# A change to a kernel

A Trainium2 kernel in Tile for eight cores. Each change is traced through the code before it is run; then its result is given, and at the end why.

## The inputs

From the reference program:

~~~python
D_MODEL = 1024
BATCH = 1
SEQ = 256
DEPTH = 2
CTX_LEN = 256
GRID_W = 64
ROPE_BASE = 10000.0
EPS = 1e-6
Q_BLOCK = 128
MLA_HEADS = 8
MLA_Q_RANK = 256
MLA_KV_RANK = 128
MLA_NOPE = 64
MLA_ROPE = 32
MLA_V = 64
MLA_QK = MLA_NOPE + MLA_ROPE
CONV_CH = 512
CONV_W = 31
GQA_HEADS = 8
GQA_KV_HEADS = 2
GQA_HD = 64
N_BRANCH = 3
IN_SIZES = (MLA_Q_RANK, MLA_KV_RANK, MLA_ROPE, 2 * CONV_CH, GQA_HEADS * GQA_HD, GQA_KV_HEADS * GQA_HD, GQA_KV_HEADS * GQA_HD, N_BRANCH * D_MODEL)
D_IN = MLA_Q_RANK + MLA_KV_RANK + MLA_ROPE + 2 * CONV_CH + GQA_HEADS * GQA_HD + 2 * GQA_KV_HEADS * GQA_HD + N_BRANCH * D_MODEL
N_EXPERTS = 16
N_GROUPS = 4
EXPERTS_PER_GROUP = N_EXPERTS // N_GROUPS
TOP_K = 2
D_EXPERT = 512
kernel_name = "hybrid_mla_conformer_gqa_moe_dit"
_drawn_inputs = setup_float32
def setup_float32(seed: int = 0) -> dict:
    key = jax.random.key(0)
    ks = jax.random.split(key, 32)
    cnt = [0]
    def nrm(shape, scale):
        k = ks[cnt[0]]
        cnt[0] += 1
        return scale * jax.random.normal(k, shape, jnp.float32)
    def gain(shape):
        return 1.0 + nrm(shape, 0.02)
    L, D, E, F = DEPTH, D_MODEL, N_EXPERTS, D_EXPERT
    return {
        'x': nrm((BATCH, SEQ, D), 1.0),
        'c': nrm((BATCH, D), 1.0),
        'ctx': nrm((BATCH, CTX_LEN, D), 1.0),
        'c_ctx': nrm((D,), 1.0),
        'w_mod': nrm((L, D, 6 * D), 0.5 * D ** -0.5),
        'b_mod': nrm((L, 6 * D), 0.02),
        'norm1_g': gain((L, D)),
        'norm2_g': gain((L, D)),
        'w_in': nrm((L, D, D_IN), D ** -0.5),
        'mla_q_norm': gain((L, MLA_Q_RANK)),
        'mla_kv_norm': gain((L, MLA_KV_RANK)),
        'mla_w_uq': nrm((L, MLA_Q_RANK, MLA_HEADS * MLA_QK), MLA_Q_RANK ** -0.5),
        'mla_w_ukv': nrm((L, MLA_KV_RANK, MLA_HEADS * (MLA_NOPE + MLA_V)), MLA_KV_RANK ** -0.5),
        'mla_q_gain': gain((L, MLA_QK)),
        'mla_k_gain': gain((L, MLA_QK)),
        'mla_w_o': nrm((L, MLA_HEADS * MLA_V, D), (MLA_HEADS * MLA_V) ** -0.5),
        'conv_w': nrm((L, CONV_W, CONV_CH), CONV_W ** -0.5),
        'conv_b': nrm((L, CONV_CH), 0.02),
        'conv_ln_g': gain((L, CONV_CH)),
        'conv_ln_b': nrm((L, CONV_CH), 0.02),
        'conv_w_o': nrm((L, CONV_CH, D), CONV_CH ** -0.5),
        'gqa_q_gain': gain((L, GQA_HD)),
        'gqa_k_gain': gain((L, GQA_HD)),
        'gqa_w_o': nrm((L, GQA_HEADS * GQA_HD, D), (GQA_HEADS * GQA_HD) ** -0.5),
        'w_out': nrm((L, D, D), D ** -0.5),
        'router_w': nrm((D, E), D ** -0.5),
        'router_bias': nrm((E,), 0.01),
        'moe_w_gate': nrm((L, E, D, F), D ** -0.5),
        'moe_w_up': nrm((L, E, D, F), D ** -0.5),
        'moe_w_down': nrm((L, E, F, D), F ** -0.5),
    }
def setup_float32(seed=0):
    import zlib
    import numpy as np
    out = dict(_drawn_inputs(seed))
    spreads = {}
    factors = {'norm1_g': 8.0,
     'mla_q_norm': 8.0,
     'mla_kv_norm': 4.573,
     'mla_q_gain': 8.0,
     'mla_k_gain': 8.0,
     'conv_b': 10.697,
     'conv_ln_g': 3.034,
     'conv_ln_b': 4.478,
     'gqa_q_gain': 8.0,
     'gqa_k_gain': 8.0}
    for name, (base, spread) in spreads.items():
        noise = np.random.default_rng([zlib.crc32(name.encode()), seed]).standard_normal(out[name].shape)
        drawn = base * np.exp(spread * noise) if base else spread * noise
        out[name] = __import__('jax').numpy.asarray(drawn.astype(out[name].dtype))
    for name, factor in factors.items():
        out[name] = (out[name] * factor).astype(out[name].dtype)
    return out
def setup_inputs():
    return {k: jnp.asarray(v).astype(jnp.bfloat16) for k, v in setup_float32(0).items()}
~~~

## The kernel

This version passes the check below. Parts that the changes do not touch are left out, as marked.

~~~python
import numpy as np
import concourse.bass as bass
from concourse import mybir
CORES = ("core_a", "core_b", "hbm")
BF = mybir.dt.bfloat16
HF = mybir.dt.float16
F32 = mybir.dt.float32
ACT = mybir.ActivationFunctionType
ALU = mybir.AluOpType
AX = mybir.AxisListType
EPS = 1e-6
GROUPS = [list(range(8))]
# ... lines 13 to 60 left out
def _consts():
    i = np.arange(128)
    ident = np.eye(128)
    onesd = np.full((128, 128), 1 / 1024)
# ... lines 65 to 87 left out
    lnsel = np.zeros((16, 128), np.float32)
# ... lines 89 to 92 left out
def kernel(tc, ins, outs):
# ... lines 94 to 102 left out
    d_ln = nc.inline_tensor(c_ln, name="const_ln")
    from contextlib import ExitStack
    es = ExitStack()
    with es:
        cst = es.enter_context(tc.sbuf_pool(name="cst", bufs=1))
        wts = es.enter_context(tc.sbuf_pool(name="wts", bufs=1))
        act = es.enter_context(tc.sbuf_pool(name="act", bufs=1))
        tmp = es.enter_context(tc.sbuf_pool(name="tmp", bufs=2))
        psm = es.enter_context(tc.psum_pool(name="psm", bufs=5))
        pss = es.enter_context(tc.psum_pool(name="pss", bufs=3))
        def mm_tile(shape, name, dt=F32):
            return psm.tile(shape, dt, name=name, tag="mm")
        def st_tile(shape, name, dt=F32):
# ... lines 116 to 123 stand in the diff
                                  reason="throttle")
            wq.append(i)
            return i
        def ag(out, in_, pattern, stream=None):
# ... lines 128 to 137 left out
        rows_c = cst.tile([16, 128], BF, name="rows_c")
        nc.sync.dma_start(out=rows_c[0:8], in_=ins["c"][0].rearrange("(k p) -> k p", p=128))
        nc.sync.dma_start(out=rows_c[8:16], in_=ins["c_ctx"][:].rearrange("(k p) -> k p", p=128))
        cmat = cst.tile([128, c_all.shape[1]], F32, name="cmat")
        nc.sync.dma_start(out=cmat[:, 0:128], in_=d_all[:, 0:128])
        rows_a = cst.tile([128, 128], BF, name="rows_a")
        nc.vector.memset(rows_a[:], 0.0)
        nc.gpsimd.dma_start(out=rows_a[16:28], in_=ins["b_mod"][:, :].rearrange("l (k p) -> (l k) p", p=128))
        nc.gpsimd.dma_start(out=rows_a[28:44], in_=ins["norm1_g"][:, :].rearrange("l (k p) -> (l k) p", p=128))
        nc.gpsimd.dma_start(out=rows_a[44:60], in_=ins["norm2_g"][:, :].rearrange("l (k p) -> (l k) p", p=128))
        nc.gpsimd.dma_start(out=rows_a[60:64], in_=ins["mla_q_norm"][:, :].rearrange("l (k p) -> (l k) p", p=128))
        nc.gpsimd.dma_start(out=rows_a[64:66], in_=ins["mla_kv_norm"][:, :])
        identf = cmat[:, 0:128]
        ident_t = cst.tile([128, 128], BF, name="ident_t")
        nc.vector.tensor_copy(ident_t[:], identf)
        ident = ident_t[:]
        onesd = cmat[:, 128:256]
# ... lines 155 to 157 left out
        blkg = cmat[:, 640:768]
        fold = cmat[:, 768:896]
        blkp = cmat[0:64, 896:960]
        f2 = cmat[0:64, 960:1024]
# ... lines 162 to 170 stand in the diff
        nc.sync.dma_start(out=xown[0:32], in_=ins["x"][0, bass.ds(pid * 32, 32)])
        nc.sync.dma_start(out=xown[32:64], in_=ins["ctx"][0, bass.ds(pid * 32, 32)])
        xrows = []
        for j in range(4):
            t = tmp.tile([128, 1024], BF, name=f"xrow{j}", tag="f2k", bufs=6)
            nc.sync.dma_start(out=t[:], in_=ins[("x", "ctx")[j // 2]][0, (j % 2) * 128:(j % 2) * 128 + 128])
            xrows.append(t)
        rows_b = cst.tile([128, 128], BF, name="rows_b")
        nc.vector.memset(rows_b[:], 0.0)
        nc.gpsimd.dma_start(out=rows_b[0:62, 0:64], in_=ins["conv_w"][:, :, :].rearrange("l w c -> (l w) c"))
        nc.gpsimd.dma_start(out=rows_b[62:64, 0:64], in_=ins["conv_b"][:, :])
        nc.gpsimd.dma_start(out=rows_b[64:66, 0:64], in_=ins["conv_ln_g"][:, :])
        nc.gpsimd.dma_start(out=rows_b[66:68, 0:64], in_=ins["conv_ln_b"][:, :])
        nc.vector.tensor_copy(rows_b[0:68, 64:128], rows_b[0:68, 0:64])
        gm = cst.tile([4, 128], BF, name="gm")
        gg = cst.tile([4, 128], BF, name="gg")
        nc.gpsimd.dma_start(out=gm[0:2, 0:96], in_=ins["mla_q_gain"][:, :])
        nc.gpsimd.dma_start(out=gm[2:4, 0:96], in_=ins["mla_k_gain"][:, :])
        nc.gpsimd.dma_start(out=gg[0:2, 0:64], in_=ins["gqa_q_gain"][:, :])
        nc.gpsimd.dma_start(out=gg[2:4, 0:64], in_=ins["gqa_k_gain"][:, :])
        tmla = cst.tile([128, 512], F32, name="tmla")
        tgqa = cst.tile([128, 512], F32, name="tgqa")
        town = cst.tile([64, 64], F32, name="town")
        sel = cst.tile([16, 256], BF, name="sel")
# ... lines 195 to 201 stand in the diff
            w["lat"] = wts.tile([128, 8, 448], BF, name="wlat")
            w["gq"] = wts.tile([128, 8, 128], BF, name="wgq")
            w["gk"] = wts.tile([128, 8, 128], BF, name="wgk")
            w["gv"] = wts.tile([128, 8, 64], BF, name="wgv")
            w["gate"] = wts.tile([128, 8, 384], BF, name="wgate")
            w["uq"] = wts.tile([128, 2, 128], BF, name="wuq")
# ... lines 208 to 218 stand in the diff
            wload(w["cin"][:, :, 0:64], wi[:, :, bass.ds(pid * 64 + 416, 64)])
            wload(w["cin"][:, :, 64:128], wi[:, :, bass.ds(pid * 64 + 928, 64)])
            wload(w["gq"][:, :, 0:64], wi[:, :, bass.ds(pid * 64 + 1440, 64)])
            wload(w["gk"][:, :, 0:64], wi[:, :, bass.ds((pid // 4) * 64 + 1952, 64)])
            wload(w["gv"][:], wi[:, :, bass.ds((pid // 4) * 64 + 2080, 64)])
            if l == 0:
                nc.sync.dma_start(out=tgqa[:], in_=d_gqa[:, :])
# ... lines 226 to 231 stand in the diff
            wload(w["wo2"][64:128], ins["gqa_w_o"][l].rearrange("(r p) f -> p r f", p=64))
# ... lines 233 to 250 stand in the diff
                wload(w[:, 2 * j:2 * j + 2],
                      ins["w_out"][l].rearrange("(k p) f -> p k f", p=128)[:, 2 * j:2 * j + 2])
            return w
        def load_down(l):
            w = wts.tile([128, 8, 1024], BF, name="wd", tag="big")
            for e in range(2):
                for j in range(2):
                    wload(w[:, 4 * e + 2 * j:4 * e + 2 * j + 2],
                          ins["moe_w_down"][l, e].rearrange("(k p) f -> p k f", p=128)[:, 2 * j:2 * j + 2])
            return w
        def load_moe(l):
            w = {}
# ... lines 263 to 277 stand in the diff
        vc = cst.tile([128, 16], F32, name="vc")
        nc.vector.tensor_copy(vc[:], vc_ps[:])
        sil = cst.tile([128, 16], F32, name="sil")
        nc.vector.tensor_scalar(sil[:], vc[:], -80.0, None, op0=ALU.max)
        nc.scalar.activation(sil[:], sil[:], ACT.Exp, scale=-1.0)
        nc.vector.tensor_scalar(sil[:], sil[:], 1.0, None, op0=ALU.add)
        nc.vector.reciprocal(sil[:], sil[:])
        nc.vector.tensor_tensor(out=sil[:], in0=sil[:], in1=vc[:], op=ALU.mult)
        s_bf = cst.tile([128, 8, 4], BF, name="s_bf")
        silv = sil[:].rearrange("p (s k) -> p k s", s=2)
        nc.vector.tensor_copy(s_bf[:, :, 0:2], silv)
        nc.vector.tensor_tensor(out=s_bf[:, :, 2:4], in0=silv, in1=s_bf[:, :, 0:2], op=ALU.subtract)
        va_ps = st_tile([128, 128], "va_ps", BF)
        nc.tensor.transpose(va_ps[:], rows_a[:], ident)
        va = cst.tile([128, 128], F32, name="va")
        nc.vector.tensor_copy(va[:], va_ps[:])
        def mod_params(l, wmod):
            ps = st_tile([128, 6, 4], "mod_ps")
            for i in range(6):
                for k in range(8):
                    nc.tensor.matmul(ps[:, i], wmod[:, k, i * 128:(i + 1) * 128], s_bf[:, k],
                                     start=(k == 0), stop=(k == 7))
            mine = act.tile([128, 6, 2], F32, name=f"mod_mine{l}")
            nc.vector.tensor_copy(mine[:], ps[:, :, 0:2])
            nc.vector.tensor_tensor(out=mine[:], in0=mine[:], in1=ps[:, :, 2:4], op=ALU.add)
# ... lines 303 to 309 stand in the diff
            G1 = act.tile([128, 8, 2], F32, name=f"G1_{l}")
            for A, j, off in ((A1, 1, 28), (A2, 4, 44)):
                nc.vector.scalar_tensor_tensor(
                    out=A[:], in0=m[:, j], scalar=1.0,
# ... lines 314 to 350 stand in the diff
                    nc.tensor.transpose(op_[:, k], xn[:, (4 * h + k) * 128:(4 * h + k + 1) * 128], identf)
                if h == 0:
# ... lines 353 to 358 stand in the diff
        nc.vector.tensor_copy(vb[:, 62:128], vb_ps[:, 62:128])
        nc.vector.tensor_scalar(vb[:, 0:62], vb_ps[:, 0:62], 0.5, None, op0=ALU.mult)
        for half in range(2):
            nc.vector.tensor_copy(
                gm[:, 96:128].rearrange("p (a h j) -> p a h j", a=2, h=2)[:, :, half],
                gm[:, 64:96].rearrange("p (a h j) -> p a h j", a=2, h=2)[:, :, 1 - half])
            nc.vector.tensor_copy(
                gg[:, 64:128].rearrange("p (a h j) -> p a h j", a=2, h=2)[:, :, half],
                gg[:, 0:64].rearrange("p (a h j) -> p a h j", a=2, h=2)[:, :, 1 - half])
        gps = st_tile([128, 3, 4], "gps", BF)
        nc.tensor.transpose(gps[:, 0], gm[:], ident[0:4, 0:4])
        nc.tensor.transpose(gps[:, 1], gg[:], ident[0:4, 0:4])
        nc.tensor.transpose(gps[0:64, 2], gm[:, 64:128], ident[0:4, 0:4])
        gv_ = cst.tile([128, 3, 4], F32, name="gvec")
        nc.vector.tensor_scalar(gv_[:, 0, 0:2], gps[:, 0, 0:2], 96.0 ** -0.5, None, op0=ALU.mult)
        nc.vector.tensor_scalar(gv_[:, 1, 0:2], gps[:, 1, 0:2], 0.125, None, op0=ALU.mult)
        nc.vector.tensor_copy(gv_[:, 0:2, 2:4], gps[:, 0:2, 2:4])
        nc.vector.tensor_copy(gv_[0:64, 2], gps[0:64, 2])
        g_mq = lambda l: gv_[:, 0, l:l + 1]
        g_mk = lambda l: gv_[0:64, 0, 2 + l:3 + l]
# ... lines 379 to 427 stand in the diff
            nsq = 1 if last else 2
# ... lines 429 to 442 stand in the diff
            def proj(ps, w, ns=2):
# ... lines 444 to 449 stand in the diff
                for c in range(NP):
# ... lines 451 to 456 stand in the diff
            lst = st_tile([128, 3, 64], "lst")
            nc.tensor.matmul(lst[:, 0], ones256, lsq[:, 0], start=True, stop=False)
# ... lines 459 to 466 stand in the diff
                gain = va[:, 60 + 2 * l + b:61 + 2 * l + b] if b < 2 else va[:, 64 + l:65 + l]
                nc.vector.scalar_tensor_tensor(out=lat[:, b], in0=lps[:, b], scalar=gain, in1=lr[:, 0 if b < 2 else 1],
                                               op0=ALU.mult, op1=ALU.mult)
            pe1 = tmp.tile([64, 64], F32, name="pe1")
            nc.vector.scalar_tensor_tensor(out=pe1[:], in0=lps[0:64, 3], scalar=g_pe(l), in1=town[:], op0=ALU.mult, op1=ALU.mult)
            pe2 = tmp.tile([64, 64], F32, name="pe2")
            nc.vector.tensor_tensor(out=pe2[:], in0=pe1[:], in1=lrp[:], op=ALU.mult)
# ... lines 474 to 506 stand in the diff
            sg = tmp.tile([128, 256], F32, name="sg", tag="f1k", bufs=6)
            nc.scalar.activation(sg[0:64], cps[64:128, 0:256], ACT.Tanh, scale=0.5)
            if not last:
                nc.scalar.activation(sg[64:128], cps[64:128, 256:512], ACT.Tanh, scale=0.5)
            yp = act.tile([128, NP, 286], HF, name="yp", tag="yp")
            nc.vector.memset(yp[:], 0.0)
            yf = tmp.tile([128, 256], F32, name="yf", tag="f1k", bufs=6)
            for s_i in range(nsq):
                sl_ = slice(64 * s_i, 64 * s_i + 64)
                nc.vector.scalar_tensor_tensor(out=yf[sl_], in0=sg[sl_], scalar=1.0, in1=cps[0:64, 256 * s_i:256 * s_i + 256], op0=ALU.add, op1=ALU.mult)
            if NP == 2:
                split(yf[0:CP], yp[0:CP, 0, 15:271], yp[0:CP, 1, 15:271])
            else:
                nc.scalar.copy(yp[0:CP, 0, 15:271], yf[0:CP])
            tc.keep_in_program_order(nc.scalar.preload_act_table_set(LNEXP))
            def qk_norm(ps, n, P, blk, gain, tab, out, nm):
                sq = tmp.tile([128, 512], F32, name="qsq", tag="f2k", bufs=6)
                nc.scalar.activation(sq[0:P, 0:n], ps, ACT.Square)
                st = st_tile([128, 512], "qst")
                nc.tensor.matmul(st[0:P, 0:n], blk, sq[0:P, 0:n], start=True, stop=True)
                r = tmp.tile([128, 512], F32, name="qr", tag="f2k", bufs=6)
                nc.scalar.activation(r[0:P, 0:n], st[0:P, 0:n], ACT.Ln, bias=epsb[0:P, 0:1])
# ... lines 529 to 541 left out
            KG = act.tile([128, 512], WF, name="KG", tag="KG")
# ... lines 543 to 573 left out
                    nc.tensor.matmul(mqps[:], wa["uq"][:, k], lk(c, k, nsq), start=(c == 0 and k == 0), stop=(c == NP - 1 and k == 1))
# ... lines 575 to 580 left out
            if not last:
                diag = build_diag(0)
            cvps = mm_tile([128, 256], "cvps")
            for w in range(31):
                for c in range(NP):
                    nc.tensor.matmul(cvps[0:CP], diag[0:CP, w, 0:CP], yp[0:CP, c, w:w + 256],
                                     start=(w == 0 and c == 0), stop=(w == 30 and c == NP - 1))
            cy = tmp.tile([128, 512], F32, name="cy", tag="f2k", bufs=6)
            cyf = act.tile([128, 256], F32, name="cyf")
            nc.scalar.activation(cyf[0:CP], cvps[0:CP], ACT.Identity, bias=vb[0:CP, 62 + l:63 + l])
            nc.vector.tensor_copy(cy[0:CP, 0:256], cyf[0:CP])
            nc.vector.tensor_tensor(out=cy[0:CP, 256:512], in0=cyf[0:CP], in1=cyf[0:CP], op=ALU.mult)
            csp = st_tile([2, 512], "csp")
            nc.tensor.matmul(csp[:], statc[0:CP], cy[0:CP], start=True, stop=True)
            cst_sb = tmp.tile([2, 512], F32, name="cst_sb", tag="f2k", bufs=6)
            nc.vector.tensor_copy(cst_sb[:], csp[:])
            call_s = act.tile([16, 512], F32, name="call_s")
            ag(call_s[:], cst_sb[:], "R p f -> S (R p) f", stream="cst")
            osb = act.tile([128, NP, 512], HF, name="osb", tag="osb")
            for br, (Q, K, V) in enumerate(((QG, KG, VG), (QM, KM, VM))):
                p0 = 64 if br == 0 else 0
                ops_ = mm_tile([128, 512], "ops")
# ... lines 603 to 609 stand in the diff
                        nc.tensor.matmul(sps[:, 0:nk * 128], Q[:, q0:q0 + 128], K[:, k0 * 128:512], start=True, stop=True)
                        nm = tmp.tile([128, 1], F32, name="nm")
                        nc.vector.tensor_reduce(out=nm[:], in_=sps[:, 0:nk * 128], axis=AX.X, op=ALU.max, negate=True)
                        Pm = tmp.tile([128, 512], WF, name="Pm", tag="f2k", bufs=6)
                        sm = tmp.tile([128, 1], F32, name="sm")
                        nc.scalar.activation(Pm[:, 0:nk * 128], sps[:, 0:nk * 128], ACT.Exp, bias=nm[:, 0:1], accum_out=sm[:, 0:1])
                        rs = tmp.tile([128, 1], F32, name="rs")
                        nc.vector.reciprocal(rs[:], sm[:])
                        nc.vector.tensor_scalar(Pm[:, 0:nk * 128], Pm[:, 0:nk * 128], rs[:, 0:1], None, op0=ALU.mult)
                        tps = st_tile([128, 4, 128], "tps", WF)
                        for j in range(nk):
                            nc.tensor.transpose(tps[:, j], Pm[:, j * 128:(j + 1) * 128], idw)
                        nc.vector.tensor_copy(PT[:, 0:nk, qt * 128:(qt + 1) * 128], tps[:, 0:nk])
                    for j in range(nk):
                        nc.tensor.matmul(ops_[p0:p0 + 64, qs * 256:(qs + 1) * 256], V[:, k0 + j], PT[:, j], start=(j == 0), stop=(j == nk - 1))
                if NP == 2:
                    split(ops_[p0:p0 + 64], osb[p0:p0 + 64, 0], osb[p0:p0 + 64, 1])
                else:
                    nc.vector.tensor_copy(osb[p0:p0 + 64, 0, 0:NQ], ops_[p0:p0 + 64, 0:NQ])
            oall = act.tile([128, 8, NP, NQ], HF, name="oall", tag="oall")
            if last:
# ... lines 631 to 668 left out
            for r in range(8):
                for c in range(NP):
                    st, sp = (r == 0 and c == 0), (r == 7 and c == NP - 1)
                    nc.tensor.matmul(pa[:], wa["wo2"][0:64, r], oall[0:64, r, c], start=st, stop=sp)
                    nc.tensor.matmul(pb[:], wa["wo2"][64:128, r], oall[64:128, r, c], start=st, stop=sp)
            pc = [mm_tile([128, 256], f"pc{s}") for s in range(nsq)]
            for r in range(8):
                for c in range(NP):
                    for s in range(nsq):
                        nc.tensor.matmul(pc[s][:], wa["wco"][64 * s:64 * s + 64, r], call[64 * s:64 * s + 64, r, c],
                                         start=(r == 0 and c == 0), stop=(r == 7 and c == NP - 1))
            m0 = tmp.tile([128, 512], F32, name="m0", tag="f2k", bufs=6)
            m1 = tmp.tile([128, 512], F32, name="m1", tag="f2k", bufs=6)
            nc.vector.scalar_tensor_tensor(out=m0[:, 0:NQ], in0=gt[:, 0, 0:NQ], scalar=1.0, in1=pa[:], op0=ALU.add, op1=ALU.mult)
            nc.vector.scalar_tensor_tensor(out=m1[:, 0:NQ], in0=gt[:, 2, 0:NQ], scalar=1.0, in1=pb[:], op0=ALU.add, op1=ALU.mult)
            nc.vector.tensor_tensor(out=m0[:, 0:NQ], in0=m0[:, 0:NQ], in1=m1[:, 0:NQ], op=ALU.add)
            for s in range(nsq):
                nc.vector.scalar_tensor_tensor(out=m1[:, 256 * s:256 * s + 256], in0=gt[:, 1, 256 * s:256 * s + 256], scalar=1.0, in1=pc[s][:], op0=ALU.add, op1=ALU.mult)
            mg = tmp.tile([128, 512], WF, name="mg", tag="f2k", bufs=6)
            nc.vector.tensor_tensor(out=mg[:, 0:NQ], in0=m0[:, 0:NQ], in1=m1[:, 0:NQ], op=ALU.add)
            NT = 32 * nsq
            mown = act.tile([128, 8, 64], WF, name="mown", tag="mown")
            if last:
                a2a(mown[:, :, 0:32], mg[:, 0:256].rearrange("p (r t) -> p r t", r=8), "R p S t -> S p R t")
            else:
                a2a(mown[:].rearrange("p r (s t) -> p r s t", s=2), mg[:].rearrange("p (s r t) -> p s r t", s=2, r=8), "R p s S t -> S p R s t")
            tc.keep_in_program_order(nc.scalar.preload_act_table_set(LNEXP))
            wops = mm_tile([128, 8, NT], "wops")
            if NP == 2:
                mwp = tmp.tile([128, 2, 8, 64], HF, name="mwp", bufs=1)
                split(mown[:], mwp[:, 0], mwp[:, 1])
                mparts = [mwp[:, 0], mwp[:, 1]]
            else:
                mparts = [mown[:, :, 0:NT]]
            for dt in range(8):
                for c in range(NP):
                    for k in range(8):
                        nc.tensor.matmul(wops[:, dt], w_o[:, k, dt * 128:(dt + 1) * 128], mparts[c][:, k],
                                         start=(c == 0 and k == 0), stop=(c == NP - 1 and k == 7))
            def residual(ps, G, k0, k1):
                d = tmp.tile([128, 8, 64], F32, name="resd", tag="f2k", bufs=6)
                dv = d[:, k0:k1, 0:NT].rearrange("p k (s t) -> p k s t", s=nsq)
                nc.vector.tensor_tensor(out=dv, in0=ps.rearrange("p k (s t) -> p k s t", s=nsq),
                                        in1=G[:, k0:k1, 0:nsq].unsqueeze(3).broadcast_to([128, k1 - k0, nsq, 32]), op=ALU.mult)
                nc.vector.tensor_tensor(out=xT[:, k0:k1, 0:NT], in0=xT[:, k0:k1, 0:NT], in1=d[:, k0:k1, 0:NT], op=ALU.add)
            residual(wops[:], mods["G1"], 0, 8)
            wd = load_down(l)
            h2f, h2p = norm_mod(mods["A2"], mods["B2"], NT, 1)
            h2 = h2p[:, 0]
            h2all = act.tile([128, 8, 8, 64], HF, name="h2all", tag="hall")
            h2v = h2all[:].rearrange("p r k n -> p (r k n)")[:, 0:64 * NT].rearrange("p (r k n) -> p r k n", r=8, k=8)
            ag(h2v.rearrange("p r k n -> p r (k n)"), h2.rearrange("p k n -> p (k n)"), "R p f -> S p R f")
            rps = st_tile([64, 16], "rps")
# ... lines 722 to 728 left out
            T = rt[0:NT]
# ... lines 730 to 732 left out
            hi = T[:, 16:24].rearrange("p (g a) -> p g a", g=4)
            lo = T[:, 24:32].rearrange("p (g a) -> p g a", g=4)
# ... lines 735 to 765 left out
            if not last:
                wa = load_attn(1)
                diag = build_diag(1)
# ... lines 769 to 789 left out
            for half in range(2):
                ov = outT[:, half].rearrange("p k n -> p (k n)")[:, 0:4 * TN].rearrange("p (k n) -> p k n", k=4)
                for d4 in range(4):
                    dt = half * 4 + d4
                    po = mm_tile([128, TN], "po")
                    for ef in range(8):
                        nc.tensor.matmul(po[:], wd[:, ef, dt * 128:(dt + 1) * 128], he[:, ef, 0:TN], start=(ef == 0), stop=(ef == 7))
                    if d4 % 2 == 0:
                        nc.scalar.copy(ov[:, d4], po[:])
                    else:
                        nc.vector.tensor_copy(ov[:, d4], po[:])
                rc = act.tile([128, 8, 4, 64], HF, name=f"rc{half}", tag=("latall", "hall")[half])
                rv = rc[:].rearrange("p r k n -> p (r k n)")[:, 0:32 * NT].rearrange("p (r k n) -> p r k n", r=8, k=4)
                a2a(rv, ov.rearrange("p k (r n) -> p k r n", r=8), "R p k S n -> S p R k n", stream=f"moe{half}")
                sps_ = st_tile([128, 4, 64], "sumps")
                spv = sps_[:].rearrange("p k n -> p (k n)")[:, 0:4 * NT]
                for r in range(8):
                    nc.tensor.matmul(spv, ident, rv[:, r].rearrange("p k n -> p (k n)"), start=(r == 0), stop=(r == 7))
                residual(spv.rearrange("p (k n) -> p k n", k=4), mods["G2"], half * 4, half * 4 + 4)
            if not last:
                mods = mods_next
        xb = tmp.tile([128, 8, 32], BF, name="xb", tag="f1k", bufs=6)
        nc.vector.tensor_copy(xb[:], xT[:, :, 0:32])
# ... lines 813 to 819 stand in the diff
        nc.sync.dma_start(out=outs[0][0].rearrange("(r p) f -> p r f", r=8), in_=fall[:])
~~~

## The check

Each version is built for the chip and then run in the instruction-level simulator with its race detector on. The run must end, and the outputs must be finite and agree with the reference within bounds. A version can fail by a data race, a semaphore race, a deadlock, NaN or inf, wrong values, a read of memory that it has not written, or a refusal by the build. The simulator fills memory that was never written with NaN and refuses most reads of bytes that still belong to an earlier tile. Tile gives a tile its slot at its first write; tiles of one tag take their slots in the order in which the code first writes them, while other ready work may be reordered; a deadlock over slots is found when the kernel is built.

## Change 1, to the kernel above

~~~diff
--- before.py
+++ after.py
@@ -116,8 +116,13 @@
             return pss.tile(shape, dt, name=name, tag="st")
         wq = []
         DEPTH = 3
+        hold = []
         def wload(out, in_):
             i = nc.sync.dma_start(out=out, in_=in_)
+            if hold:
+                tc.add_manual_dep(i.ins, hold.pop().ins.name,
+                                  mybir.DependencyInfo(mybir.DependencyClass.Sync, mybir.DependencyReason.DATA),
+                                  reason="exchange first")
             if len(wq) >= DEPTH:
                 tc.add_manual_dep(i.ins, wq[-DEPTH].ins.name,
                                   mybir.DependencyInfo(mybir.DependencyClass.Sync, mybir.DependencyReason.DATA),
@@ -162,9 +167,8 @@
         statc = cmat[:, 1024:1026]
         def load_mod(l):
             w = wts.tile([128, 8, 768], BF, name="wmod", tag="big")
-            for j in range(3):
-                wload(w[:, :, j * 256:(j + 1) * 256],
-                      ins["w_mod"][l].rearrange("(k p) f -> p k f", p=128)[:, :, j * 256:(j + 1) * 256])
+            for j in range(4):
+                wload(w[:, 2 * j:2 * j + 2], ins["w_mod"][l].rearrange("(k p) f -> p k f", p=128)[:, 2 * j:2 * j + 2])
             return w
         wmod = load_mod(0)
         xown = tmp.tile([64, 1024], BF, name="xown", tag="f2k", bufs=6)
@@ -195,7 +199,7 @@
         lnsel = cst.tile([16, 128], F32, name="lnsel")
         rw = cst.tile([128, 8, 16], BF, name="rw")
         rbias_b = cst.tile([64, 16], BF, name="rbias_b")
-        def load_attn(l, after=None):
+        def load_attn(l):
             w = {}
             wi = ins["w_in"][l].rearrange("(k p) f -> p k f", p=128)
             w["cin"] = wts.tile([128, 8, 128], BF, name="wcin")
@@ -208,11 +212,9 @@
             w["ukv"] = wts.tile([128, 128], BF, name="wukv")
             w["wo2"] = wts.tile([128, 8, 128], BF, name="wo2")
             w["wco"] = wts.tile([128, 8, 128], BF, name="wco")
-            i = wload(w["lat"][:, :, 0:416], wi[:, :, 0:416])
-            if after is not None:
-                tc.add_manual_dep(i.ins, after.ins.name,
-                                  mybir.DependencyInfo(mybir.DependencyClass.Sync, mybir.DependencyReason.DATA),
-                                  reason="exchange first")
+            wload(w["lat"][:, 0:4, 0:416], wi[:, 0:4, 0:416])
+            wload(w["lat"][:, 4:8, 0:416], wi[:, 4:8, 0:416])
+            if l == 0:
                 nc.sync.dma_start(out=cmat[:, 128:], in_=d_all[:, 128:])
                 nc.sync.dma_start(out=town[:], in_=d_own[bass.ds(pid, 1)].rearrange("o p f -> (o p) f"))
                 nc.sync.dma_start(out=sel[:], in_=d_sel[bass.ds(pid, 1)].rearrange("o p f -> (o p) f"))
@@ -226,6 +228,14 @@
                 nc.sync.dma_start(out=tmla[:], in_=d_mla[:, :])
             wload(w["uq"][:, :, 0:96], ins["mla_w_uq"][l].rearrange("(k p) f -> p k f", p=128))
             wload(w["ukv"][:], ins["mla_w_ukv"][l])
+            return w
+        def partner(t, o, n):
+            for half in range(2):
+                nc.vector.tensor_copy(
+                    t[:, :, o + n:o + 2 * n].rearrange("p k (a h j) -> p k a h j", a=2, h=2)[:, :, :, half],
+                    t[:, :, o:o + n].rearrange("p k (a h j) -> p k a h j", a=2, h=2)[:, :, :, 1 - half])
+        def load_attn2(l, w):
+            wi = ins["w_in"][l].rearrange("(k p) f -> p k f", p=128)
             for j in range(3):
                 wload(w["gate"][:, :, j * 128:(j + 1) * 128], wi[:, :, bass.ds(pid * 128 + 2208 + 1024 * j, 128)])
             wload(w["wo2"][0:64], ins["mla_w_o"][l].rearrange("(r p) f -> p r f", p=64))
@@ -233,18 +243,6 @@
             wload(w["wco"][0:64], ins["conv_w_o"][l].rearrange("(r p) f -> p r f", p=64))
             if l == 0:
                 wload(w["wco"][64:128], ins["conv_w_o"][l].rearrange("(r p) f -> p r f", p=64))
-            for half in range(2):
-                nc.vector.tensor_copy(
-                    w["lat"][:, :, 416:448].rearrange("p k (a h j) -> p k a h j", a=2, h=2)[:, :, :, half],
-                    w["lat"][:, :, 384:416].rearrange("p k (a h j) -> p k a h j", a=2, h=2)[:, :, :, 1 - half])
-                nc.vector.tensor_copy(
-                    w["uq"][:, :, 96:128].rearrange("p k (a h j) -> p k a h j", a=2, h=2)[:, :, :, half],
-                    w["uq"][:, :, 64:96].rearrange("p k (a h j) -> p k a h j", a=2, h=2)[:, :, :, 1 - half])
-                for n in ("gq", "gk"):
-                    nc.vector.tensor_copy(
-                        w[n][:, :, 64:128].rearrange("p k (a h j) -> p k a h j", a=2, h=2)[:, :, :, half],
-                        w[n][:, :, 0:64].rearrange("p k (a h j) -> p k a h j", a=2, h=2)[:, :, :, 1 - half])
-            return w
         def load_out(l):
             w = wts.tile([128, 8, 1024], BF, name="wout", tag="big")
             for j in range(4):
@@ -263,15 +261,16 @@
             for e in range(2):
                 for nm, key in (("g", "moe_w_gate"), ("u", "moe_w_up")):
                     t = wts.tile([128, 8, 512], BF, name=f"w{nm}{e}")
-                    for j in range(2):
-                        wload(t[:, :, 256 * j:256 * (j + 1)],
-                              ins[key][l, e].rearrange("(k p) f -> p k f", p=128)[:, :, 256 * j:256 * (j + 1)])
+                    for j in range(4):
+                        wload(t[:, 2 * j:2 * j + 2], ins[key][l, e].rearrange("(k p) f -> p k f", p=128)[:, 2 * j:2 * j + 2])
                     w[nm, e] = t
             return w
         identh = cst.tile([128, 128], HF, name="identh")
         nc.vector.tensor_copy(identh[:], ident)
         epsb = cst.tile([128, 1], F32, name="epsb")
         nc.vector.memset(epsb[:], EPS)
+        region = tc.manual_schedule(engines={mybir.EngineType.PE, mybir.EngineType.Activation, mybir.EngineType.DVE})
+        region.__enter__()
         ident16 = ident[0:16, 0:16]
         vc_ps = st_tile([128, 16], "vc_ps", BF)
         nc.tensor.transpose(vc_ps[:], rows_c[:], ident16)
@@ -303,7 +302,10 @@
             fin_ = nc.vector.tensor_tensor(out=mine[:], in0=mine[:],
                                     in1=va[:, 16 + 6 * l:22 + 6 * l].unsqueeze(2).broadcast_to([128, 6, 2]), op=ALU.add)
             allm = act.tile([128, 8, 12], F32, name=f"mod_all{l}")
+            last_op[0] = fin_
             ag(allm[:], mine[:].rearrange("p i s -> p (i s)"), "R p f -> S p R f")
+            return allm
+        def mod_finish(l, allm):
             m = allm[:].rearrange("p r f -> p (r f)").rearrange("p (j k s) -> p j k s", j=6, k=8)
             A1 = act.tile([128, 8, 2], F32, name=f"A1_{l}")
             A2 = act.tile([128, 8, 2], F32, name=f"A2_{l}")
@@ -314,37 +316,18 @@
                     in1=va[:, off + 8 * l:off + 8 + 8 * l].unsqueeze(2).broadcast_to([128, 8, 2]),
                     op0=ALU.add, op1=ALU.mult)
             nc.vector.tensor_scalar(G1[:], m[:, 2], 0.5, None, op0=ALU.mult)
-            return dict(A1=A1[:], B1=m[:, 0], G1=G1[:], A2=A2[:], B2=m[:, 3], G2=m[:, 5], done=fin_)
-        with tc.high_priority():
-            mods = mod_params(0, wmod)
-        wa = load_attn(0, mods["done"])
-        nc.sync.dma_start(out=lnsel[:], in_=d_ln[:, :])
-        nc.sync.dma_start(out=rw[:], in_=ins["router_w"][:, :].rearrange("(k p) e -> p k e", p=128))
-        nc.sync.dma_start(out=rbias_b[:], in_=ins["router_bias"][None, :].broadcast_to([64, 16]))
-        wmod1 = load_mod(1)
-        xT = cst.tile([128, 8, 64], F32, name="xT")
-        xps = st_tile([128, 8, 64], "xps", BF)
-        for k in range(8):
-            nc.tensor.transpose(xps[:, k], xown[:, k * 128:(k + 1) * 128], ident[0:64, 0:64])
-        nc.vector.tensor_copy(xT[:], xps[:])
+            return dict(A1=A1[:], B1=m[:, 0], G1=G1[:], A2=A2[:], B2=m[:, 3], G2=m[:, 5])
         ssq = cst.tile([128, 5], F32, name="ssq")
         def row_norm(src, P, j, eng):
-            junk = tmp.tile([128, 1024], BF, name="junk", tag="f2kj", bufs=1)
+            junk = tmp.tile([128, 1024], BF, name="junk", tag="hT", bufs=1)
             nc.scalar.activation(junk[0:P], src[0:P], ACT.Square, accum_out=ssq[0:P, j:j + 1])
             nc.scalar.activation(ssq[0:P, j:j + 1], ssq[0:P, j:j + 1], ACT.Ln, scale=1.0 / 1024, bias=epsb[0:P, 0:1])
             nc.scalar.activation(ssq[0:P, j:j + 1], ssq[0:P, j:j + 1], ACT.Exp, scale=-0.5)
-            xn = tmp.tile([128, 1024], F32, name="xn", tag="PT")
+            xn = tmp.tile([128, 1024], F32, name="xn", tag="PT", bufs=3)
             eng.tensor_scalar(xn[0:P], src[0:P], ssq[0:P, j:j + 1], None, op0=ALU.mult)
             return xn
-        xn = row_norm(xown, 64, 4, nc.vector)
-        xoT = act.tile([128, 8, 64], F32, name="xoT", tag="KG")
-        op_ = mm_tile([128, 8, 64], "xops")
-        for k in range(8):
-            nc.tensor.transpose(op_[:, k], xn[0:64, k * 128:(k + 1) * 128], identf[0:64, 0:64])
-        nc.vector.tensor_copy(xoT[:], op_[:])
         xnT = act.tile([128, 8, 512], F32, name="xnT", tag="oall")
-        for j in range(4):
-            xn = row_norm(xrows[j], 128, j, nc.vector)
+        def row_tile(j, xn):
             for h in range(2):
                 op_ = mm_tile([128, 4, 128], "xnps")
                 for k in range(4):
@@ -353,6 +336,69 @@
                     nc.scalar.copy(xnT[:, 0:4, j * 128:(j + 1) * 128], op_[:])
                 else:
                     nc.vector.tensor_copy(xnT[:, 4:8, j * 128:(j + 1) * 128], op_[:])
+        def build_diag(l):
+            dg = act.tile([128, 31, 128], BF, name="diag", tag="diag")
+            for w0, w1 in ((0, 8), (8, 16), (16, 24), (24, 31)):
+                i = nc.gpsimd.tensor_tensor(out=dg[:, w0:w1], in0=ident.unsqueeze(1).broadcast_to([128, w1 - w0, 128]),
+                                        in1=vb[:, 31 * l + w0:31 * l + w1].unsqueeze(2).broadcast_to([128, w1 - w0, 128]), op=ALU.mult)
+                tc.keep_in_program_order(i)
+            return dg
+        def rstd_from(ps, shape, name):
+            r = tmp.tile(shape, F32, name=name, tag=name)
+            nc.scalar.activation(r[:], ps, ACT.Ln, bias=epsb[0:shape[0], 0:1])
+            nc.scalar.activation(r[:], r[:], ACT.Exp, scale=-0.5)
+            return r
+        def split(src, hi, lo):
+            nc.scalar.copy(hi, src)
+            return nc.vector.tensor_tensor(out=lo, in0=src, in1=hi, op=ALU.subtract)
+        def norm_mod(A, B, ntok, parts, pre=None):
+            ns = ntok // 32
+            xv = xT[:, :, 0:ntok]
+            t1 = tmp.tile([128, 8, ntok], F32, name="nt1", tag="f2k", bufs=6)
+            if pre is None:
+                sq = tmp.tile([128, 8, ntok], F32, name="nsq", tag="f2k", bufs=6)
+                nc.scalar.activation(sq[:], xv, ACT.Square)
+                ps = st_tile([128, ntok], "nps")
+                for k in range(8):
+                    nc.tensor.matmul(ps[:], onesd, sq[:, k], start=(k == 0), stop=(k == 7))
+                r = rstd_from(ps[:], [128, ntok], "nr")
+                nc.vector.tensor_tensor(out=t1[:], in0=xv, in1=r[:].unsqueeze(1).broadcast_to([128, 8, ntok]), op=ALU.mult)
+                src4 = t1[:].rearrange("p k (s t) -> p k s t", s=ns)
+            else:
+                src4 = pre.rearrange("p k (s t) -> p k s t", s=ns)
+            v4 = t1[:].rearrange("p k (s t) -> p k s t", s=ns)
+            nc.vector.tensor_tensor(out=v4, in0=src4, in1=A[:, :, 0:ns].unsqueeze(3).broadcast_to([128, 8, ns, 32]), op=ALU.mult)
+            nc.vector.tensor_tensor(out=v4, in0=v4, in1=B[:, :, 0:ns].unsqueeze(3).broadcast_to([128, 8, ns, 32]), op=ALU.add)
+            h = tmp.tile([128, parts, 8, ntok], HF, name="hT", tag="hT", bufs=1)
+            if parts == 2:
+                split(t1[:], h[:, 0], h[:, 1])
+            else:
+                nc.scalar.copy(h[:, 0], t1[:])
+            return t1, h
+        last_op = [None]
+        xT = cst.tile([128, 8, 64], F32, name="xT")
+        xn = row_norm(xown, 64, 4, nc.vector)
+        xn0 = row_norm(xrows[0], 128, 0, nc.vector)
+        modall = mod_params(0, wmod)
+        hold.append(last_op[0])
+        wa = load_attn(0)
+        xoT = act.tile([128, 8, 64], F32, name="xoT", tag="KG")
+        op_ = mm_tile([128, 8, 64], "xops")
+        for k in range(8):
+            nc.tensor.transpose(op_[:, k], xn[0:64, k * 128:(k + 1) * 128], identf[0:64, 0:64])
+        nc.vector.tensor_copy(xoT[:], op_[:])
+        xps = st_tile([128, 8, 64], "xps", BF)
+        for k in range(8):
+            nc.tensor.transpose(xps[:, k], xown[:, k * 128:(k + 1) * 128], ident[0:64, 0:64])
+        nc.vector.tensor_copy(xT[:], xps[:])
+        xn1 = row_norm(xrows[1], 128, 1, nc.vector)
+        row_tile(0, xn0)
+        mods = mod_finish(0, modall)
+        _, hT0 = norm_mod(mods["A1"], mods["B1"], 64, 2, xoT[:])
+        xn2 = row_norm(xrows[2], 128, 2, nc.vector)
+        row_tile(1, xn1)
+        xn3 = row_norm(xrows[3], 128, 3, nc.vector)
+        row_tile(2, xn2)
         vb_ps = st_tile([128, 128], "vb_ps", BF)
         nc.tensor.transpose(vb_ps[:], rows_b[:], ident)
         vb = cst.tile([128, 128], F32, name="vb")
@@ -379,49 +425,6 @@
         g_gq = lambda l: gv_[:, 1, l:l + 1]
         g_gk = lambda l: gv_[:, 1, 2 + l:3 + l]
         g_pe = lambda l: gv_[0:64, 2, 2 + l:3 + l]
-        rwf = cst.tile([128, 8, 16], F32, name="rwf")
-        nc.vector.tensor_copy(rwf[:], rw[:])
-        rbias = cst.tile([64, 16], F32, name="rbias")
-        nc.vector.tensor_copy(rbias[:], rbias_b[:])
-        def build_diag(l):
-            dg = act.tile([128, 31, 128], BF, name="diag", tag="diag")
-            for w0, w1 in ((0, 8), (8, 16), (16, 24), (24, 31)):
-                i = nc.gpsimd.tensor_tensor(out=dg[:, w0:w1], in0=ident.unsqueeze(1).broadcast_to([128, w1 - w0, 128]),
-                                        in1=vb[:, 31 * l + w0:31 * l + w1].unsqueeze(2).broadcast_to([128, w1 - w0, 128]), op=ALU.mult)
-                tc.keep_in_program_order(i)
-            return dg
-        def rstd_from(ps, shape, name):
-            r = tmp.tile(shape, F32, name=name, tag=name)
-            nc.scalar.activation(r[:], ps, ACT.Ln, bias=epsb[0:shape[0], 0:1])
-            nc.scalar.activation(r[:], r[:], ACT.Exp, scale=-0.5)
-            return r
-        def split(src, hi, lo):
-            nc.scalar.copy(hi, src)
-            nc.vector.tensor_tensor(out=lo, in0=src, in1=hi, op=ALU.subtract)
-        def norm_mod(A, B, ntok, parts, pre=None):
-            ns = ntok // 32
-            xv = xT[:, :, 0:ntok]
-            t1 = tmp.tile([128, 8, ntok], F32, name="nt1", tag="f2k", bufs=6)
-            if pre is None:
-                sq = tmp.tile([128, 8, ntok], F32, name="nsq", tag="f2k", bufs=6)
-                nc.scalar.activation(sq[:], xv, ACT.Square)
-                ps = st_tile([128, ntok], "nps")
-                for k in range(8):
-                    nc.tensor.matmul(ps[:], onesd, sq[:, k], start=(k == 0), stop=(k == 7))
-                r = rstd_from(ps[:], [128, ntok], "nr")
-                nc.vector.tensor_tensor(out=t1[:], in0=xv, in1=r[:].unsqueeze(1).broadcast_to([128, 8, ntok]), op=ALU.mult)
-                src4 = t1[:].rearrange("p k (s t) -> p k s t", s=ns)
-            else:
-                src4 = pre.rearrange("p k (s t) -> p k s t", s=ns)
-            v4 = t1[:].rearrange("p k (s t) -> p k s t", s=ns)
-            nc.vector.tensor_tensor(out=v4, in0=src4, in1=A[:, :, 0:ns].unsqueeze(3).broadcast_to([128, 8, ns, 32]), op=ALU.mult)
-            nc.vector.tensor_tensor(out=v4, in0=v4, in1=B[:, :, 0:ns].unsqueeze(3).broadcast_to([128, 8, ns, 32]), op=ALU.add)
-            h = tmp.tile([128, parts, 8, ntok], HF, name="hT", tag="hT", bufs=1)
-            if parts == 2:
-                split(t1[:], h[:, 0], h[:, 1])
-            else:
-                nc.scalar.copy(h[:, 0], t1[:])
-            return t1, h
         for l in range(2):
             last = l == 1
             NQ = 256 if last else 512
@@ -429,14 +432,14 @@
             NP = 1 if last else 2
             WF = HF if last else F32
             idw = identh[:] if last else identf
-            with tc.high_priority():
-                _, hT = norm_mod(mods["A1"], mods["B1"], 64, NP, None if last else xoT[:])
             if last:
+                _, hT = norm_mod(mods["A1"], mods["B1"], 64, 1)
                 hall = act.tile([128, 8, NP, 8, 64], HF, name="hall", tag="hall")
                 ag(hall[:].rearrange("p r c k n -> p r (c k n)"), hT[:].rearrange("p c k n -> p (c k n)"), "R p f -> S p R f")
                 def hk(c, k, ns=2):
                     return hall[:, :, c, k].rearrange("p r (s t) -> p s r t", s=2)[:, 0:ns]
             else:
+                hT = hT0
                 hall = act.tile([128, 2, 8, 512], HF, name="hall0", tag="hall")
                 def hk(c, k, ns=2):
                     return hall[:, c, k, 0:256 * ns]
@@ -444,6 +447,26 @@
                 for c in range(NP):
                     for k in range(8):
                         nc.tensor.matmul(ps, w(k), hk(c, k, ns), start=(c == 0 and k == 0), stop=(c == NP - 1 and k == 7))
+            if last:
+                for t_, o_, n_ in ((wa["lat"], 384, 32), (wa["gk"], 0, 64), (wa["gq"], 0, 64), (wa["uq"], 64, 32)):
+                    partner(t_, o_, n_)
+                hmod = lambda *ks: None
+            else:
+                partner(wa["lat"], 384, 32)
+                def hmod(*ks):
+                    for k in ks:
+                        t = tmp.tile([128, 512], F32, name="hmod", tag="f2k", bufs=6)
+                        for s in range(2):
+                            ts_ = slice(256 * s, 256 * s + 256)
+                            if k in (1, 4, 7):
+                                nc.scalar.activation(t[:, ts_], xnT[:, k, ts_], ACT.Identity,
+                                                     scale=mods["A1"][:, k, s:s + 1], bias=mods["B1"][:, k, s:s + 1])
+                            else:
+                                nc.vector.tensor_scalar(t[:, ts_], xnT[:, k, ts_], mods["A1"][:, k, s:s + 1],
+                                                        mods["B1"][:, k, s:s + 1], op0=ALU.mult, op1=ALU.add)
+                        nc.scalar.copy(hall[:, 0, k], t[:])
+                        eng = nc.gpsimd if k in (1, 4, 6) else nc.vector
+                        eng.tensor_tensor(out=hall[:, 1, k], in0=t[:], in1=hall[:, 0, k], op=ALU.subtract)
             lps = st_tile([128, 4, 64], "lps")
             for b in range(4):
                 P = 128 if b < 3 else 64
@@ -451,6 +474,8 @@
                     for k in range(8):
                         nc.tensor.matmul(lps[0:P, b], wa["lat"][:, k, b * 128:b * 128 + P], hT[:, c, k],
                                          start=(c == 0 and k == 0), stop=(c == NP - 1 and k == 7))
+            if not last:
+                row_tile(3, xn3)
             lsq = tmp.tile([128, 4, 64], F32, name="lsq", bufs=1)
             nc.scalar.activation(lsq[:, 0:3], lps[:, 0:3], ACT.Square)
             nc.scalar.activation(lsq[0:64, 3], lps[0:64, 3], ACT.Square)
@@ -459,8 +484,10 @@
             nc.tensor.matmul(lst[:, 0], ones256, lsq[:, 1], start=False, stop=True)
             nc.tensor.matmul(lst[:, 1], ones128, lsq[:, 2], start=True, stop=True)
             nc.tensor.matmul(lst[0:64, 2], blkp, lsq[0:64, 3], start=True, stop=True)
+            hmod(0)
             lr = rstd_from(lst[:, 0:2], [128, 2, 64], "lr")
             lrp = rstd_from(lst[0:64, 2], [64, 64], "lrp")
+            hmod(1)
             lat = act.tile([128, 4, 64], F32, name="lat")
             nc.vector.memset(lat[:], 0.0)
             for b in range(3):
@@ -474,33 +501,36 @@
             peps = st_tile([128, 64], "peps")
             nc.tensor.matmul(peps[64:128], f2, pe2[:], start=True, stop=True)
             nc.vector.tensor_copy(lat[64:128, 3], peps[64:128])
+            hmod(2)
             latp = tmp.tile([128, NP, 4, 64], HF, name="latp", tag="latp", bufs=1)
             if NP == 2:
-                split(lat[:], latp[:, 0], latp[:, 1])
-            else:
-                nc.scalar.copy(latp[:, 0], lat[:])
+                lat_done = split(lat[:], latp[:, 0], latp[:, 1])
+            else:
+                lat_done = nc.scalar.copy(latp[:, 0], lat[:])
             latall = act.tile([128, 8, NP, 4, 64], HF, name="latall", tag="latall")
             ag(latall[:].rearrange("p r c k n -> p r (c k n)"), latp[:].rearrange("p c k n -> p (c k n)"), "R p f -> S p R f", stream="lat")
             def lk(c, b, ns=2):
                 return latall[:, :, c, b].rearrange("p r (s t) -> p s r t", s=2)[:, 0:ns]
+            hold.append(lat_done)
+            load_attn2(l, wa)
+            hmod(3, 4, 5, 6, 7)
             if not last:
-                mods_next = mod_params(1, wmod1)
+                for t_, o_, n_ in ((wa["gk"], 0, 64), (wa["gq"], 0, 64), (wa["uq"], 64, 32)):
+                    partner(t_, o_, n_)
+                region.__exit__(None, None, None)
+            if not last:
+                nc.sync.dma_start(out=lnsel[:], in_=d_ln[:, :])
+                nc.sync.dma_start(out=rw[:], in_=ins["router_w"][:, :].rearrange("(k p) e -> p k e", p=128))
+                nc.sync.dma_start(out=rbias_b[:], in_=ins["router_bias"][None, :].broadcast_to([64, 16]))
+                wmod1 = load_mod(1)
+                rwf = cst.tile([128, 8, 16], F32, name="rwf")
+                nc.vector.tensor_copy(rwf[:], rw[:])
+                rbias = cst.tile([64, 16], F32, name="rbias")
+                nc.vector.tensor_copy(rbias[:], rbias_b[:])
+                modall = mod_params(1, wmod1)
+                mods_next = mod_finish(1, modall)
             w_o = load_out(l)
             wm = load_moe(l)
-            if not last:
-                for k in range(8):
-                    t = tmp.tile([128, 512], F32, name="hmod", tag="f2k", bufs=6)
-                    for s in range(2):
-                        ts_ = slice(256 * s, 256 * s + 256)
-                        if k in (1, 4, 7):
-                            nc.scalar.activation(t[:, ts_], xnT[:, k, ts_], ACT.Identity,
-                                                 scale=mods["A1"][:, k, s:s + 1], bias=mods["B1"][:, k, s:s + 1])
-                        else:
-                            nc.vector.tensor_scalar(t[:, ts_], xnT[:, k, ts_], mods["A1"][:, k, s:s + 1],
-                                                    mods["B1"][:, k, s:s + 1], op0=ALU.mult, op1=ALU.add)
-                    nc.scalar.copy(hall[:, 0, k], t[:])
-                    eng = nc.gpsimd if k in (1, 4, 6) else nc.vector
-                    eng.tensor_tensor(out=hall[:, 1, k], in0=t[:], in1=hall[:, 0, k], op=ALU.subtract)
             cps = mm_tile([128, NQ], "cps")
             proj(cps[:], lambda k: wa["cin"][:, k], nsq)
             CP = 64 if last else 128
@@ -603,7 +633,7 @@
                 for qs in range(nsq):
                     k0 = 0 if qs == 0 else 2
                     nk = 4 - k0
-                    PT = tmp.tile([128, 4, 256], WF, name="PT", tag="PT")
+                    PT = tmp.tile([128, 4, 256], WF, name="PT", tag="PT", bufs=3)
                     for qt in range(2):
                         q0 = qs * 256 + qt * 128
                         sps = mm_tile([128, 512], "sps")
@@ -813,7 +843,7 @@
         fps = st_tile([32, 1024], "fps", BF)
         for k in range(8):
             nc.tensor.transpose(fps[:, k * 128:(k + 1) * 128], xb[:, k], ident)
-        fin = tmp.tile([32, 1024], BF, name="fin", tag="PT")
+        fin = tmp.tile([32, 1024], BF, name="fin", tag="PT", bufs=3)
         nc.vector.tensor_copy(fin[:], fps[:])
         fall = wts.tile([32, 8, 1024], BF, name="fall", tag="big")
         ag(fall[:], fin[:], "R p f -> S p R f")
~~~

### Trace

1. The hunks, in order.
 - `wload`: new list `hold`; a held instruction becomes a Sync predecessor of the next weight DMA.
 - `load_mod`: three column pieces become four pieces of two k-blocks.
 - `load_attn`: the `after` argument goes, the `lat` load is halved, and the gate, `wo2` and `wco` loads move to `load_attn2`. The partner copies become `partner`.
 - `load_moe`: four k-pieces per tensor.
 - `tc.manual_schedule` over PE, Activation and DVE is entered after `epsb`.
 - `mod_params` is split, with `mod_finish` and `last_op`.
 - `row_norm`: `junk` moves from tag `f2kj` to tag `hT`, `bufs=1`; tag `PT` gets `bufs=3`.
 - `row_tile` is new; `build_diag`, `rstd_from`, `split` and `norm_mod` move up.
 - A new prologue interleaves row norms, `norm_mod` and row tiles.
 - In the loop, `hT = hT0` for l=0, `hmod` is spread over the latent work, `row_tile(3, xn3)` follows the `lps` matmuls, and the region exits after the partner copies.
 - Loads of `lnsel`, `rw`, `rbias_b` and `wmod1` move after that exit.
 - `PT` and `fin` carry `bufs=3`.

2. Do the split loads cover their tiles? `load_mod`: j=0 writes k 0:2, j=1 2:4, j=3 6:8, with all 768 columns, so `wmod` is full. `load_moe`: j=0..3 again covers 8 blocks of 512. `lat` is written 0:4 and 4:8 in columns 0:416, and 416:448 come from `partner(wa["lat"], 384, 32)`, whose target is 416:448 and source 384:416. It comes before the `lps` loop. Complete.

3. Does `hold` make a cycle? `last_op[0] = fin_` is set in `mod_params`, and `hold.append(last_op[0])` precedes `load_attn(0)`. The first `lat` DMA then waits for `fin_`. `fin_` needs `wmod`, `va` and `s_bf`; their printed producers are earlier loads, queued before the held DMA. `pop` empties the list, so only one DMA is held. The second use holds the first gate DMA on `lat_done`, which `split` now returns and the `scalar.copy` branch also returns. Neither instruction needs the gate weights. No cycle arises here.

4. Are names bound before use? `last_op`, `norm_mod` and `row_norm` are bound before the calls. `vb` is read inside `build_diag`, first called in the loop after `vb` exists. `hmod` reads `mods`, set by `mod_finish(0, modall)`. For l=1, `wa = load_attn(1)` runs near the end of l=0, and `load_attn2(1, wa)` runs in the second trip. `wco[64:128]` is skipped there, and with nsq=1 only rows 0:64 are read. Bound everywhere.

5. Tag `PT`, three slots of 4096 bytes. First writes: `xn`(own) slot 0, `xn0` slot 1, `xn1` slot 2, `xn2` needs `xn`(own) released, `xn3` needs `xn0` released. The `xops` transposes read `xn`(own) before `row_norm(xrows[2])`, and `row_tile(0, xn0)` precedes `xn3`. Three slots suffice for this order.

6. Tag `f2k`, six slots. `xown` and `xrow0..3` take five, `nt1` the sixth. `hmod(0)` takes the seventh allocation and needs a slot released: the readers of `xown` are the own row norm and the `xps` transposes, both earlier. `hmod(1)` needs another released slot, and `xrow0` is read only by the row norm. No block.

7. Tag `hT`, one slot. `junk` is 1024 × 2 = 2048 bytes; `hT` for l=0 is 2 × 8 × 64 × 2 = 2048 bytes, both in `tmp`. Order of first writes in the code: junk(own), junk(0), junk(1), `hT0` (from `_, hT0 = norm_mod(...)`), junk(2), junk(3). The first three junks have no reader beyond their own activation, so each slot change clears. `hT0` can then take the slot after junk(1). Question: what releases `hT0` so that junk(2) can be written?

8. The readers of `hT0`: in `norm_mod` the `split` writes `h[:, 0]`, then reads it to form `h[:, 1]`. Then in the loop `hT = hT0`, and the l=0 branch does no all-gather of it. The `lps` matmuls read `hT[:, c, k]`. The last of those is therefore the release point. So junk(2), `nc.scalar.activation(junk[0:P], src[0:P], ACT.Square, accum_out=ssq[...])` for `xrows[2]`, waits for the `lps` matmuls.

9. Can the `lps` matmuls run before junk(2)? By data alone they need `wa["lat"]`, its partner columns and `hT0`, nothing of `xn2`. Outside a pinned order PE could run them first. But the code is inside `region = tc.manual_schedule(engines={PE, Activation, DVE})`, entered after `epsb` and exited only after the late partner copies. This takes `manual_schedule` to mean that those engines keep the written order, which is what its name and the hand interleaving say.

10. PE's written order there: `row_tile(0, xn0)`, `row_tile(1, xn1)`, `row_tile(2, xn2)`, the `vb_ps` transpose, the `gps` transposes, then the `lps` matmuls. `row_tile(2, xn2)` transposes `xn[:, (4 * h + k) * 128:...]` of `xn2`. `xn2` is written by `eng.tensor_scalar(xn[0:P], src[0:P], ssq[0:P, j:j + 1], ...)`, whose `ssq` column 2 comes from junk(2)'s `accum_out` followed by Ln and Exp on ACT.

11. The ring is: junk(2) on ACT waits for release of `hT0`; that waits for `lps` on PE; `lps` stands behind the `xn2` transposes on PE; those wait for `xn2` on DVE; `xn2` waits for `ssq` from junk(2). A second ring runs through DVE: `partner(wa["lat"], ...)` feeds the `lat` columns 416:448 read by `lps` block 3 (384:448), and it is written after the `xn2` scaling on DVE. Nothing breaks either ring. In the earlier code `junk` had its own tag `f2kj`, so this wait did not exist.

12. Could the slot order differ, with junk(2) ahead of `hT0`? The writes are both on ACT, and tiles of one tag are first written in code order, so `hT0` comes first. junk(2) and junk(3) both come after it.

13. Remaining places. `hmod` on GpSimd reads only SBUF (`t`, `hall`), legal since GpSimd cannot touch PSUM, as the Trainium skill's PSUM page states. `row_tile(3, xn3)` precedes `hmod(0)`, so `xnT` is whole by then, yet `xn3` also stands behind junk(3). Space: `f2kj` gives back 2048 bytes, `PT` adds 4096, a small growth; the total is not printed in full.

14. Weighing: loads, names and the other tags hold. The single `hT` slot is shared by `hT0` and by junks that must finish before `hT0`'s reader under the pinned order. That is certain on every schedule the region allows, and a slot deadlock is found at build. The remaining doubt is the exact force of `manual_schedule`. The forecast is a deadlock.

Verdict before the run: it deadlocks (chance of passing: 8 in 100).

### Result

The version deadlocked.

~~~text
concourse.bass_interp.DeadlockException: Deadlock detected!
Tile yp_1897 (needed by I-1898, InstMemset from kernel.py::542) is waiting for a slot of tag 'yp' (without tag= or offset=, a tile's tag is its name) of pool 'act' (bufs=1); all of that tag's slots are held by yp_681.
Tile junk_337 (needed by I-338, InstActivation from kernel.py::323) is waiting for a slot of tag 'hT' of pool 'tmp' (bufs=1); all of that tag's slots are held by hT_334.
If the tiles on a line above must be live at the same time, raise bufs= for their tag or give some of them another tag.
Core 0, ins I-339, InstActivation from kernel.py::324 deadlocked waiting for instruction I-338, InstActivation from kernel.py::323 to complete in instruction I-339
Core 0, ins I-340, InstActivation from kernel.py::325 deadlocked waiting for instruction I-339, InstActivation from kernel.py::324 to complete in instruction I-340
Core 0, ins I-342, InstTensorScalarPtr from kernel.py::327 deadlocked waiting for instruction I-340, InstActivation from kernel.py::325 to complete in instruction I-342
Core 0, ins I-348, InstTensorCopy from kernel.py::336 deadlocked waiting for instruction I-340, InstActivation from kernel.py::325 to start in instruction I-348
Core 0, ins I-354, InstTensorCopy from kernel.py::338 deadlocked waiting for instruction I-342, InstTensorScalarPtr from kernel.py::327 to start in instruction I-354
Core 0, ins I-356, InstActivation from kernel.py::323 deadlocked waiting for instruction I-348, InstTensorCopy from kernel.py::336 to start in instruction I-356
Core 0, ins I-356, InstActivation from kernel.py::323 deadlocked waiting for instruction I-338, InstActivation from kernel.py::323 to start in instruction I-356
Core 0, ins I-357, InstActivation from kernel.py::324 deadlocked waiting for instruction I-356, InstActivation from kernel.py::323 to complete in instruction I-357
[cut]
~~~

## Trying a fix

Steps 7 to 11 found it: `junk_337`, first written by I-338, is the third row tile's junk and waits for `hT_334`, which is `hT0`. The `junk` line's tag is the fault. Junk needs 2048 idle bytes: `mwp` has exactly those, unused until `w_o`; restoring `f2kj` would cost more space.

~~~diff
--- before.py
+++ after.py
@@ -320,5 +320,5 @@
         ssq = cst.tile([128, 5], F32, name="ssq")
         def row_norm(src, P, j, eng):
-            junk = tmp.tile([128, 1024], BF, name="junk", tag="hT", bufs=1)
+            junk = tmp.tile([128, 1024], BF, name="junk", tag="mwp", bufs=1)
             nc.scalar.activation(junk[0:P], src[0:P], ACT.Square, accum_out=ssq[0:P, j:j + 1])
             nc.scalar.activation(ssq[0:P, j:j + 1], ssq[0:P, j:j + 1], ACT.Ln, scale=1.0 / 1024, bias=epsb[0:P, 0:1])
~~~

All five junks are written before `mwp`, and each is freed by its own Square, so I-338 no longer waits for the `lps` matmuls. The slot waits counted in `PT`, `f2k` and the PSUM tags point backward in the written order. `yp_1897` is likely a follower. `mwp` is also 2048 bytes, so no space is added. The left-out exchange code and a race hidden by the deadlock remain as risks. Chance of passing: 85 in 100.

The patched version passed the check.

The run confirms that the retag ends the deadlock and that the left-out code hid nothing the check finds; the patched version was not run on a chip. It shows no cause for the `yp_1897` line beyond its vanishing with the patch. The patch cures the fault for the check. It keeps the interleaving and the third `PT` slot, and gives up only the sharing of `hT` by `junk`.

## Why change 1 failed

Rule, from the message, the code and the settled slot order: a `bufs=1` tag has one slot, taken in first-write order, so with the engines pinned a holder's last reader must not stand behind work that needs the next holder. Before the change three things protected these lines: `junk` had its own tag `f2kj`, `hT` was first written after all row norms, and the engines were not pinned.

On a chip. The build stops while the instructions are being ordered, so no program exists and nothing reaches a chip.

The trace in hindsight. Steps 7 to 11 decided it, and they hold. Recounted: 1024 × 2 and 2 × 8 × 64 × 2 both give 2048 bytes; `PT` has three slots for five row-norm tiles, as step 5 says.

Step 9 rested on a guess, that `manual_schedule` keeps the written order. The message supports it: I-348, a later copy, waits for I-340, and I-354 waits for I-342 "to start". The left-out space total was not needed, and the patched version adds nothing to it. The trace named no independent second fault, and the run showed none; the DVE ring in step 11 needs the same blocked junk and goes with the retag.

To carry over. When a scratch tile is moved onto a `bufs=1` tag inside a pinned engine order, list that tag's first writes in code order and check that neither a holder's last reader nor anything that reader depends on stands, on its engine, behind work that needs the next holder.
